# A change to a kernel

A Trainium2 kernel in raw Bass. Each change is traced through the code before it is run; then its result is given, and at the end why.

## The inputs

From the reference program:

~~~python
D_MODEL = 1024
BATCH = 1
SEQ = 512
DEPTH = 2
N_MEM = 256
EPS = 1e-6
SC_WIDTH = D_MODEL // 2
SC_GROUPS = 8
CONV_K = 3
POOL_WIDTH = D_MODEL // 2
POOL_WINDOWS = (2, 4, 8, 16)
POOL_GROUP = POOL_WIDTH // len(POOL_WINDOWS)
EVEN_IN = 3 * SC_WIDTH + POOL_WIDTH
EVEN_MIX = SC_WIDTH + POOL_WIDTH
ML_HEADS = 4
ML_HEAD_DIM = 128
ML_WIDTH = ML_HEADS * ML_HEAD_DIM
ML_CHUNK = 64
MLA_HEADS = 8
QK_NOPE = 64
QK_ROPE = 32
V_DIM = 64
Q_LORA = 384
KV_LORA = 256
MLA_WIDTH = MLA_HEADS * V_DIM
Q_BLOCK = 128
ROPE_THETA = 10000.0
ODD_SIZES = (ML_WIDTH, ML_WIDTH, ML_WIDTH, ML_WIDTH, 2 * ML_HEADS, Q_LORA, KV_LORA, QK_ROPE)
ODD_SPLIT = tuple(int(v) for v in np.cumsum(ODD_SIZES)[:-1])
ODD_IN = sum(ODD_SIZES)
ODD_MIX = ML_WIDTH + MLA_WIDTH
XA_HEADS = 4
XA_HEAD_DIM = 128
XA_WIDTH = XA_HEADS * XA_HEAD_DIM
FFN_HIDDEN = ((8 * D_MODEL + 3 * 256 - 1) // (3 * 256)) * 256
N_EVEN = (DEPTH + 1) // 2
N_ODD = DEPTH // 2
D_MIX = D_MODEL
N_DIRS = 2
DN_HEADS = 4
DN_DK = 128
def setup_inputs(seed=0):
    out = dict(first_inputs(seed))
    for name, value in second_inputs(seed + 1).items():
        if name != "x":
            out[name + "_2"] = value
    return out
def setup_inputs(seed=0):
    import zlib
    import numpy as np
    out = dict(_drawn_inputs(seed))
    spreads = {}
    factors = {'norm_xattn_g': 4.639,
     'mem_norm_g': 3.179,
     'od_q_norm_g': 8.0,
     'od_kv_norm_g': 6.548,
     'ffn1_norm_2': 3.444,
     'dn_norm_2': 19.439,
     'hy_f_freq_2': 8.0,
     'hy_norm_2': 13.217,
     'ffn2_norm_2': 5.882,
     'final_norm_2': 8.42}
    for name, (base, spread) in spreads.items():
        noise = np.random.default_rng([zlib.crc32(name.encode()), seed]).standard_normal(out[name].shape)
        drawn = base * np.exp(spread * noise) if base else spread * noise
        out[name] = __import__('jax').numpy.asarray(drawn.astype(out[name].dtype))
    for name, factor in factors.items():
        out[name] = (out[name] * factor).astype(out[name].dtype)
    return out
~~~

## The kernel

This version passes the check below. Parts that the changes do not touch are left out, as marked.

~~~python
from contextlib import ExitStack
import numpy as np
import concourse.bass as bass
from concourse import mybir
ALU = mybir.AluOpType
ACT = mybir.ActivationFunctionType
AX = mybir.AxisListType
F32 = mybir.dt.float32
F32R = mybir.dt.float32r
P = 128
S = 512
TC = S // P
# ... lines 13 to 22 left out
NEG = -1e30
# ... lines 24 to 28 left out
class Stage:
    def __init__(self, kind, name="", gain="", src="", dest="", out="", chunks=0, n=0, c0=0, d0=0, k0=0,
                 nb=0, kc=0, upb=1, bpu=1, scale=1.0, layer=0, step=0, half=False, whole=False, first=0, hold=False):
# ... lines 32 to 35 left out
        self.out, self.scale = out, scale
# ... lines 37 to 40 left out
        self.layer, self.step = layer, step
# ... lines 42 to 51 left out
def ffn(name, norm, scale):
    return [Stage("norm", gain=norm, src="X", c0=0, d0=0, chunks=KD),
            linear(name + "_gu", KF, KD, out="ffn"),
            linear(name + "_down", D // 256, KF, upb=3, out="resid", scale=scale, src="hid")]
def cross_attention(layer):
    return [Stage("mem", gain=f"mem{layer}", chunks=KD),
# ... lines 58 to 62 left out
            linear(f"xo{layer}", 4, 4, bpu=2, out="resid", scale=1.0, src="h")]
def schedule():
    stages = []
    stages += [Stage("norm", gain="mix0", src="X", c0=0, d0=0, chunks=KD), linear("ev_in", 8, KD, out="even"),
               Stage("even", chunks=8), linear("ev_out", 4, KD, out="resid", scale=1.0, src="h")]
    stages += cross_attention(0) + ffn("ffn0", "ffn0", 1.0)
    stages += [Stage("norm", gain="mix1", src="X", c0=0, d0=0, chunks=KD),
# ... lines 70 to 74 left out
               linear("od_out", 4, KD, out="resid", scale=1.0, src="h", whole=True)]
    stages += cross_attention(1) + ffn("ffn1", "ffn1", 1.0)
    for l in range(2):
        stages += ffn(f"b{l}f1", f"ffn1n{l}", 0.5)
        stages += [Stage("norm", gain=f"mixn{l}", src="X", c0=0, d0=0, chunks=KD),
# ... lines 80 to 92 left out
                   linear(f"b{l}out", 4, KD, out="resid", scale=1.0, src="h", whole=True)]
# ... lines 94 to 305 left out
def const2_columns():
    i = np.arange(P)
    negs = [np.where(i[None, :] < i[:, None], NEG, 0.0), np.where(i[None, :] > i[:, None], NEG, 0.0)]
    slow, fast = np.log(1e-2) / 1.5, np.log(1e-2) / 0.3
    deltas = np.abs(np.linspace(slow, fast, 512, dtype=np.float32)).astype(np.float64)
    parts = {"negs": np.concatenate(negs, 1), "triT": i[:, None] >= i[None, :],
# ... lines 312 to 362 left out
def build(nc, wall, xT, memT, params, consts, pos, poolw, params2, consts2, feats, decays, mats, filters, out):
# ... lines 364 to 369 left out
    with ctx:
# ... lines 371 to 415 left out
        RS = place("RS", [P, S], at=(nc.sbuf_usable_end - 4 * S) // 32 * 32 - 4 * S)
# ... lines 417 to 436 left out
        XS = put("XS", [P, 2, 3, TC])
# ... lines 438 to 447 left out
        MS = place("MS", [P, 3, TC], at=put.at[0] + 4 * 2 * S)
        COS = place("COS", [P, S], at=put.at[0])
        SIN = place("SIN", [P, S], at=put.at[0] + 4 * S)
        RS_OD = VM[:, 0, :]
# ... lines 452 to 468 left out
        ident4 = ident.unsqueeze(1).to_broadcast([P, TC, P])
# ... lines 470 to 476 left out
        ACC = ctx.enter_context(nc.psum_tensor("ACC", [P, 4, S], F32))
        MIX = ctx.enter_context(nc.psum_tensor("MIX", [P, 4, S], F32))
# ... lines 479 to 557 left out
        cv_done = sem("cv_done")
# ... lines 559 to 570 left out
        dn_gb = sem("dn_gb")
# ... lines 572 to 574 left out
        dn_dg = sem("dn_dg")
        dn_dt = sem("dn_dt")
# ... lines 577 to 695 left out
        negs = CON2[:, ccol2["negs"][0]:ccol2["negs"][0] + 2 * P].rearrange("p (d n) -> p d n", d=2)
# ... lines 697 to 704 left out
        DT = put("DT", [P, 4, 2, TC, P])
        G16 = put("G16", [P, TC, 16])
        GT = put("GT", [P, 11, 2, TC, 4])
        GL = put("GL", [P, 7, TC, 8])
# ... lines 709 to 763 left out
        def _(sp):
# ... lines 765 to 780 left out
            for st in stages:
                if st.kind == "delta":
                    L = st.layer
                    for h in range(4):
                        sp.wait_ge(dn_at, 4 * L + h + 1)
                        for b in range(4):
                            rows = slice(32 * b, 32 * b + 32)
                            for d in range(2):
                                sp.dma_start(blocks_in.rearrange("(d b h c) r x -> d b h r c x", d=2, b=4, h=4)[d, b, h],
                                             DT[rows, h, d, :, rows]).then_inc(blocks_sent, 16)
# ... lines 791 to 809 left out
        def _(pool):
# ... lines 811 to 815 left out
            for st in stages:
# ... lines 817 to 823 left out
                if st.kind == "delta":
                    l = st.layer
                    pool.wait_ge(block_done, st.b0)
                    pool.dma_start(FWK[:].rearrange("p a b c d -> p (a b c d)"), mats[:, 0:2048]).then_inc(kf_fwd, 16)
                    pool.wait_ge(kf_grown, 2 * l + 2)
                    pool.memset(BX[:], 0.0)
# ... lines 830 to 841 stand in the diff
                            pool.wait_ge(kf_sp, 4 * l + 2)
                            pool.memset(XIT[:, 1], 0.0).then_inc(dn_zero, 1)
                        pool.wait_ge(kf_ev, 8 * l + n + 1)
                        pool.dma_start(spectra[o, :, fc, 2 * i:2 * i + 2], (SQ, T)[i][:]).then_inc(kf_out[i], 16)
                    pool.wait_ge(kf_fd, 8 * l + 8)
                    for i in range(2):
# ... lines 848 to 856 left out
                if st.kind == "net" and st.step == 0:
# ... lines 858 to 871 left out
                    pool.tensor_tensor(WF[64:P, :, 0, :], WF[64:P, :, 0, :], grow[64:P].unsqueeze(1).to_broadcast([64, 2, S]), ALU.mult)\
# ... lines 873 to 876 left out
        def _(pe):
# ... lines 878 to 983 left out
            def joined_opening(st, norm):
                def products(j, ms, ks):
                    bank, slot = 2 * ((st.b0 + j) % 2), (st.u0 + j) % 2
                    for k in ks:
                        for m in ms:
                            c0 = (2 * k + m) * P
                            last = three(ACC[:, bank + m, :], WH[slot][:, c0:c0 + P], WL[slot][:, c0:c0 + P], HH[:, k, :], HL[:, k, :],
                                         k == 0, k == KD - 1)
                    return last
# ... lines 993 to 995 left out
                products(0, range(2), range(4))
# ... lines 997 to 999 left out
                products(1, [0], range(4))
                late_scale(norm)
                products(1, [1], range(4))
                for c in range(4):
                    pe.wait_ge(h_ready, norm.h0 + c + 1)
                    last = products(0, range(2), [4 + c])
                last.then_inc(unit_done, 1)
                products(1, range(2), range(4, 8)).then_inc(unit_done, 1)
            def cells_opening(st):
                cell = st.hall - 4
                def products(j, ms, ks):
                    bank, slot = 2 * ((st.b0 + j) % 2), (st.u0 + j) % 2
                    for k in ks:
                        for m in ms:
                            c0 = (2 * k + m) * P
                            last = three(ACC[:, bank + m, :], WH[slot][:, c0:c0 + P], WL[slot][:, c0:c0 + P], HH[:, k, :], HL[:, k, :],
                                         k == 4, k == 3)
                    return last
# ... lines 1018 to 1020 left out
                products(0, range(2), [4])
                head_squares(3)
                products(0, range(2), range(5, 8))
                pe.wait_ge(w_lo, st.u0 + 2)
                products(1, [1 - last_sums], range(4, 8))
# ... lines 1026 to 1028 left out
                products(1, [last_sums], range(4, 8))
                for k in range(4):
                    pe.wait_ge(h_ready, cell + k + 1)
                    last = products(0, range(2), [k])
                last.then_inc(unit_done, 1)
                products(1, range(2), range(4)).then_inc(unit_done, 1)
# ... lines 1035 to 1113 left out
            def pe_xattn(st):
# ... lines 1115 to 1124 left out
                def turn(h):
                    pe.wait_ge(xs_probs, o + h + 1)
                    if h >= 1:
                        pe.wait_ge(xs_copied, o + h)
                    for mc in range(MC):
                        for tc in range(TC):
                            mm = pe.transpose(MIX[:, mc, tc * P:tc * P + P],
                                              XP[:, h % 2, tc, mc * P:mc * P + P], ident)
                    mm.then_inc(xs_turned, 1)
# ... lines 1134 to 1144 left out
                turn(0)
                scores(3)
                turn(1)
                output(0)
                turn(2)
                output(1)
                turn(3)
                output(2)
                output(3)
            def pe_prep(st):
# ... lines 1155 to 1171 left out
                if st.step == 5:
# ... lines 1173 to 1176 left out
                    g8 = GL[:, 3]
# ... lines 1178 to 1180 left out
            def pe_delta(st):
                L = st.layer
                g8 = GL[:, 3]
                pe.wait_ge(block_done, st.b0)
                pe.wait_ge(dn_kn, 4 * L + 4)
                def sums_of_g(h):
# ... lines 1187 to 1193 stand in the diff
                                           tri if d == 0 else triT, start=True, stop=True)
                    mm.then_inc(dn_gb, 1)
                def products(h):
                    if h:
                        pe.wait_ge(dn_at, 4 * L + h)
                    for c in range(TC):
                        cs = slice(c * P, c * P + P)
                        mm = pe.matmul(ACC[:, 2 + c // 2, 256 * (c % 2):256 * (c % 2) + 256], DQ[:, 4 + h, cs],
                                       DQ[:, h:h + 5:4, cs], start=True, stop=True)
                    mm.then_inc(dn_kq, 1)
                def turn(h):
                    if h == 0:
                        pe.wait_ge(silu_done, 2 * L + 2)
                    else:
                        pe.wait_ge(dn_kv, 4 * L + h)
                    for c in range(TC):
                        pe.transpose(MIX[:, 0, c * P:c * P + P], DQ[:, 4 + h, c * P:c * P + P], ident)
                        mm = pe.transpose(MIX[:, 1, c * P:c * P + P], DQ[:, 8 + h, c * P:c * P + P], ident)
                    mm.then_inc(dn_tok, 1)
# ... lines 1213 to 1217 left out
                def left(p, a, lev):
# ... lines 1219 to 1226 left out
                    for c in range(TC):
                        for d in range(2):
                            for near, far in joined(d, lev):
                                mm = pe.matmul(ACC[far, 2 * a + d, columns(c, near)], DT[near, h, d, c, far], XI[near, d, TC * h + c, near],
# ... lines 1231 to 1304 left out
                                           stop=(s == TC - 1), skip_group_check=True)
                    if s == TC - 1:
                        mm.then_inc(dn_o, 1)
                def filters_made(o, q):
                    p, kc = q // 2, q % 2
                    bank = (ACC[:, 0:2], MIX[:, 2:4], MIX[:, 0:2], ACC[:, 2:4])[q]
                    if o:
# ... lines 1312 to 1318 stand in the diff
                        pe.wait_ge(dn_at, 4 * L + 4)
                    first = 1 + p + 2 * P * kc
                    for k in range(2):
                        mm = pe.matmul(bank[:, k, :], HD[:, first:first + 2 * P - 1:2], WF[:, o, k, :], start=True, stop=True)
                    mm.then_inc(kf_f, 1)
                def filter_spectrum(o, fc):
# ... lines 1325 to 1338 left out
                sums_of_g(1)
                turn(0)
                products(0)
                sums_of_g(2)
                turn(1)
                products(1)
# ... lines 1345 to 1357 stand in the diff
                pe.wait_ge(kf_fwd, 16 * (L + 1))
                for o in range(2):
                    for fc in range(2):
                        filter_spectrum(o, fc)
                pe.wait_ge(kf_ev, 8 * L + 6)
                keep_clock(ACC[:, 0, :], 12)
# ... lines 1364 to 1505 left out
            def pe_mla(st):
# ... lines 1507 to 1527 left out
                def turn(h):
                    pe.wait_ge(ma_probs, h + 1)
                    if h:
                        pe.wait_ge(ma_copied, 3 * h)
                    for kcs in ((0,), (1, 3), (2,)):
                        if kcs == (2,):
                            pe.wait_ge(ma_copied, 3 * h + 1)
                        for kc in kcs:
                            for tc in range(kc, TC):
                                mm = pe.transpose(causal_turned(kc)[:, (tc - kc) * P:(tc - kc) * P + P], MP[:, tc, kc * P:kc * P + P], ident)
                        mm.then_inc(ma_turned, 1)
# ... lines 1539 to 1550 left out
                turn(0)
                for h in range(1, 8):
                    if h < 7:
                        scores(h + 1)
                    turn(h)
                    output(h - 1)
                output(7)
            def pe_mlstm(st):
                pe.wait_ge(ma_copied, 24)
                pe.wait_ge(ml_acts, 3)
                def head(h):
                    if h:
                        pe.wait_ge(ml_decay, h)
                    pe.matmul(MIX[:, 0, :], ident[64:68, 64 + h:65 + h].to_broadcast([4, P]), FROW, start=True, stop=True)
                    pe.matmul(MIX[:, 1, :], ident[64:68, 64 + h:65 + h].to_broadcast([4, P]), FROW, start=True, stop=False)
# ... lines 1566 to 1573 left out
                def sums(h):
# ... lines 1575 to 1589 left out
                for h in range(3):
                    head(h + 1)
                    sums(h)
# ... lines 1593 to 1595 left out
                sums(3)
# ... lines 1597 to 1617 left out
        def _(act):
# ... lines 1619 to 1627 left out
            def act_linear(st):
                def period(i):
                    for j in in_period(st, i):
# ... lines 1631 to 1677 left out
                        if st.out in ("conv5", "conv3"):
                            act.wait_ge(block_done, b + 1)
                            for m in range(2):
                                ch = i * 4 + (2 * (st.first + j) + m)
                                dst = DEST[st.dest][:, bass.ds(ch, 1), :].rearrange("p a n -> p (a n)")
                                if st.out == "conv5":
                                    a = act.activation(dst, CVT[:, j, m, :], ACT.Copy,
                                                       scale=PAR2[:, bass.ds(ch + (pcol[f"conv5{st.layer}"][0] + 24), 1)])
                                else:
                                    a = act.activation(dst, CVT[:, j, m, :], ACT.Identity,
                                                       scale=PAR2[:, bass.ds(ch + (pcol[f"conv3{st.layer}"][0] + 12), 1)],
                                                       bias=PAR2[:, bass.ds(ch + pcol[f"conv3b{st.layer}"][0], 1)])
# ... lines 1690 to 1704 left out
            def late_hi(st, first, end):
# ... lines 1706 to 1712 left out
                for c in range(first, end):
# ... lines 1714 to 1720 left out
                    act.activation(HH[:, slot_of(st, c), :], X[:, c, :], ACT.Copy, scale=gain_of(st, c)).then_inc(h_hi, 1)
# ... lines 1722 to 1746 left out
            def act_root(st):
                act.wait_ge(sq_used, st.su0 + (1 if st.paired else st.n))
                act.activation(RN[:, 0, :], MIX[:, 0, 0:TC], ACT.Sqrt, bias=EPSC[:], scale=1.0 / (P * st.n)).then_inc(root_ready, 1)
# ... lines 1750 to 1780 left out
            def act_xattn(st):
                o = st.nth * XH
                def exponents(h):
# ... lines 1784 to 1786 left out
                    for tc in range(TC):
                        src = ACC[:, 2 * (h % 2):2 * (h % 2) + 2, :].rearrange("p a (b n) -> p (a b) n", b=2)[:, tc]
                        a = act.activation(XP[:, h % 2, tc, :], src, ACT.Exp, bias=XS[:, h % 2, 0, tc:tc + 1],
                                           scale=float(P) ** -0.5, accum_out=XS[:, h % 2, 1, tc:tc + 1])
# ... lines 1791 to 1810 left out
            def gate_softplus():
                act.wait_ge(ml_gates, 1)
                step(act.activation(GROW, GROW, ACT.Exp, scale=-1.0))
                act.activation(GROW, GROW, ACT.Ln, bias=ONES[64:68, 0:1]).then_inc(ml_acts, 1)
# ... lines 1815 to 1820 left out
            def latent_roots():
                act.wait_ge(sq_used, latent.su0 + 1)
                act.activation(RN[:, 0, :], MIX[:, 0, 0:TC], ACT.Sqrt, bias=EPSC[:], scale=1.0 / (3 * P))
                act.activation(RN[:, 5, :], MIX[:, 0, TC:2 * TC], ACT.Sqrt, bias=EPSC[:], scale=1.0 / (2 * P)).then_inc(root_ready, 1)
# ... lines 1825 to 1834 left out
            def memory_root():
                act.wait_ge(mem_pe, 1)
                act.activation(RN[:, 0, 0:MC], MIX[:, 0, 0:MC], ACT.Sqrt, bias=EPSC[:], scale=1.0 / D).then_inc(mem_act, 1)
            def act_silu_qk(st):
                act.wait_ge(cv_done, 12 * st.nth + 6)
# ... lines 1840 to 1842 left out
            def act_prep(st):
# ... lines 1844 to 1852 left out
                if st.step == 3:
# ... lines 1854 to 1856 left out
                    act.activation(GL[:, 0], G16[:, :, 0:8], ACT.Sigmoid)
                    act.activation(GL[:, 2], GL[:, 1], ACT.Exp, scale=-1.0)
                    act.activation(GL[:, 4, 0, :], PAR2[:, pcol[f"alog{L}"][0]:pcol[f"alog{L}"][0] + 8], ACT.Exp).then_inc(dn_ge, 1)
                    act.wait_ge(dn_ge, 4 * L + 2)
                    act.activation(GL[:, 6], GL[:, 0], ACT.Ln)
                    act.activation(GL[:, 5], GL[:, 2], ACT.Ln, bias=ONES[:, 0:1]).then_inc(dn_ge, 1)
# ... lines 1863 to 1867 left out
                if st.step == 5:
                    act.wait_ge(dn_gc, 2 * L + 2)
                    for k in range(3):
                        a = act.activation(GT[:, 3 + k], GT[:, k], ACT.Exp)
                    a.then_inc(dn_ge, 1)
            def act_delta(st):
                L = st.layer
                act.wait_ge(block_done, st.b0)
                EG = GT[:, 3]
# ... lines 1877 to 1884 stand in the diff
                    act.activation(T[:, h % 2, :], sums[:, 1, :], ACT.Exp).then_inc(dn_e1, 1)
                def copy_tokens(h):
                    o = 4 * L + h
                    act.wait_ge(dn_tok, o + 1)
                    act.wait_ge(dn_kq, o + 1)
                    act.activation(DQ[:, 4 + h:9 + h:4, :], MIX[:, 0:2, :], ACT.Copy).then_inc(dn_kv, 1)
                def grown_keys(p, a):
# ... lines 1892 to 1896 left out
                    for d in range(2):
                        for c in range(TC):
                            k = act.activation(KG[:, a, d, c, :], DQ[:, 4 + h, c * P:c * P + P], ACT.Copy, scale=EG[:, d, c, h:h + 1])
# ... lines 1900 to 1903 left out
                def copy_keys(p, a):
                    act.wait_ge(dn_uw, 4 * L + 2 * p + a + 1)
                    act.activation(WT[:, 2 * p + a].rearrange("p d c n -> p d (c n)"), ACC[:, 2 * a:2 * a + 2, :], ACT.Copy,
                                   scale=-1.0).then_inc(dn_wt, 1)
# ... lines 1908 to 2015 left out
            def key_roped():
                act.wait_ge(rope_done, 1)
                act.activation(KM[64:96, :, :], SQ[0:32, 0, :].unsqueeze(1).to_broadcast([32, 8, S]), ACT.Copy).then_inc(rope_act, 1)
# ... lines 2019 to 2023 left out
            def act_mla(st):
                act.wait_ge(ml_columns, 1)
                act.activation(LA[:].rearrange("p a b -> p (a b)"), MIX[:, 3, 0:16], ACT.Copy)
                act.activation(LN0[:], MIX[:, 3, 16:32], ACT.Exp).then_inc(ml_acts, 1)
                for h in range(8):
# ... lines 2029 to 2035 left out
                    for tc in (1, 3, 2, 0):
                        a = act.activation(MP[:, tc, 0:P * (tc + 1)], causal_scores(h)[tc], ACT.Exp, bias=MS[:, 0, tc:tc + 1],
                                           scale=96.0 ** -0.5, accum_out=MS[:, 1, tc:tc + 1])
# ... lines 2039 to 2055 left out
            def act_mlstm(st):
                act.wait_ge(ml_acts, 3)
                for h in range(4):
# ... lines 2059 to 2061 left out
                    for kc in range(TC):
                        a, n = COFF[kc], S - kc * P
                        d = act.activation(LE[:, a:a + P], MIX[:, 1, kc * P:kc * P + P], ACT.Exp, bias=LA[:, kc, h:h + 1])
                        if n > P:
                            act.activation(LE[:, a + P:a + n], MIX[:, 0, (kc + 1) * P:S], ACT.Exp, bias=LA[:, kc, h:h + 1])
# ... lines 2067 to 2093 left out
        def _(v):
            step = Steps(v, dve_step)
            fin = Steps(v, fin_step)
            def split_lo(n, add, i, st=None):
                v.wait_ge(w_hi, n + add + 1)
                cols = unit_columns(n, add, st)
                v.tensor_tensor(WL[n % 2][:, 0:cols], RAW[n % 2][:, 0:cols], WH[n % 2][:, 0:cols], ALU.subtract).then_inc(w_lo, 1)
            def dve_linear(st):
                per = {"ffn": 2, "even": 7, "conv5": 14, "conv3": 6}.get(st.out, 0)
                n0 = step.n + st.opens
                scale = RS_OD if st.name[:3] == "od_" else RS[:]
                scale2 = scale.unsqueeze(1).to_broadcast([P, 2, S])
# ... lines 2106 to 2115 left out
                def period(i):
                    if not (st.opens and isinstance(i, int) and i == 0) and not unrolled(st):
                        step.n = i * per + n0
                    for j in in_period(st, i):
# ... lines 2120 to 2143 left out
                        if st.opens and isinstance(i, int) and i == j == 0:
                            split_lo(st.u0 + 2, 0, i)
                            v.wait_ge(scale_ready, st.norm.nrm + 1)
                            step(v.tensor_copy(scale, MIX[:, 1, :]))
                        two = ACC[:, 2 * pair:2 * pair + 2, :]
                        off = i * (2 * st.bpu) + (j + (st.first if st.out == "fm" else 0))
                        if st.out in ("conv5", "conv3"):
# ... lines 2151 to 2158 left out
                            for k in taps:
                                for m in range(2):
# ... lines 2161 to 2167 left out
                                    if k == taps[-1] and m == 1:
                                        tap.then_inc(cv_done, 1)
                                    else:
                                        step(tap)
                            v.wait_ge(cv_done, cv)
                        elif st.out == "fm" and st.half and isinstance(off, int) and off == st.nb - 1:
                            v.tensor_tensor(DEST[st.dest][:, 2 * off, :], two[:, 0, :], scale, ALU.mult).then_inc(block_done, 1)
# ... lines 2175 to 2191 left out
                        elif st.out == "tm" and st.scaled:
                            v.tensor_tensor(DEST[st.dest][:, :, bass.ds(off * 256, 256)],
                                            two.rearrange("p a (b n) -> p (a b) n", b=2),
                                            RN[:, 4, :].unsqueeze(2).to_broadcast([P, TC, 256]), ALU.mult).then_inc(block_done, 1)
# ... lines 2196 to 2203 left out
                        elif st.out == "resid":
                            x2 = X[:, bass.ds(off * 2, 2), :]
                            v.scalar_tensor_tensor(x2, two, st.scale, x2, ALU.mult, ALU.add).then_inc(block_done, 1)
# ... lines 2207 to 2213 left out
                        elif st.out == "ffn":
                            f = i * 2 + (st.ffn * KF + j)
                            v.tensor_tensor(SG[:], two[:, 0, :], scale, ALU.mult).then_inc(gate_ready, 1)
                            if not (isinstance(i, int) and f < 2):
                                v.wait_ge(hid_ready, f - 1)
                            v.tensor_tensor(T[:, j, :], two[:, 1, :], scale, ALU.mult).then_inc(block_done, 1)
# ... lines 2220 to 2224 left out
                            v.tensor_tensor(HIDL[:, bass.ds(off, 1), :], T[:, j:j + 1, :], HIDH[:, bass.ds(off, 1), :],
                                            ALU.subtract).then_inc(hid_ready, 1)
# ... lines 2227 to 2229 left out
                        elif st.out == "even" and j == 0:
                            v.wait_ge(ev_gc, i + 1)
                            v.tensor_tensor(EV_U[:], two[:, 1, :], scale, ALU.mult).then_inc(block_done, 1)
                            v.wait_ge(block_done, b + 1)
                            step(v.tensor_tensor(EV_U[:], EV_U[:], EV_GC[:], ALU.mult))
                            step(v.tensor_tensor(EV_U[:], EV_U[:], scale, ALU.mult))
# ... lines 2236 to 2239 left out
                            if i == 3:
                                v.wait_ge(mem_pe, 2)
                                v.tensor_tensor(MEM[:], MEM[:], MIX[:, 1, 0:M_MEM].unsqueeze(1).to_broadcast([P, KD, M_MEM]), ALU.mult)\
                                    .then_inc(mem_dve, 1)
                                v.wait_ge(mem_dve, 3)
                        elif st.out == "even":
                            ya, one = EV_YA[:, bass.ds(i, 1), :], scale.unsqueeze(1)
                            step(v.tensor_tensor(ya, two[:, 0:1, :], one, ALU.mult))
                            step(v.tensor_tensor(ya, ya, EV_CV[:].unsqueeze(1), ALU.mult))
# ... lines 2249 to 2260 left out
            def chunks(h0, n, produce, dests, width=S):
                for c in range(n + 1):
# ... lines 2263 to 2266 left out
                    if c:
                        v.wait_ge(h_hi, h0 + c)
                        v.tensor_tensor(HL[:, dests[c - 1], 0:width], T[:, (h0 + c - 1) % 2, 0:width],
                                        HH[:, dests[c - 1], 0:width], ALU.subtract).then_inc(h_ready, 1)
# ... lines 2271 to 2286 left out
            def dve_diag(st):
# ... lines 2288 to 2302 left out
                v.tensor_tensor(DIAG.rearrange("p (a b) -> p a b", a=TC), ident4,
                                total.unsqueeze(2).to_broadcast([P, TC, P]), ALU.mult).then_inc(diag_ready, 1)
# ... lines 2305 to 2307 left out
            def late_chunks(st, first, end):
                for c in range(first, end):
                    if st.b0 == 0 and c == 2:
                        v.wait_ge(w_hi, 1)
                        v.tensor_tensor(WL[0][:, 8 * P:], RAW[0][:, 8 * P:], WH[0][:, 8 * P:], ALU.subtract).then_inc(w_lo, 1)
# ... lines 2313 to 2315 left out
                    v.scalar_tensor_tensor(HL[:, slot_of(st, c), :], X[:, c, :], gain_of(st, c), HH[:, slot_of(st, c), :], ALU.mult, ALU.subtract)\
# ... lines 2317 to 2322 left out
            def fused_scales():
# ... lines 2324 to 2326 left out
                v.tensor_tensor(T[:, 1, :].rearrange("p (a b) -> p a b", a=TC), ident4,
                                RN[:, 4, :].unsqueeze(2).to_broadcast([P, TC, P]), ALU.mult)
# ... lines 2329 to 2363 left out
            def pooled_values(at):
# ... lines 2365 to 2373 left out
                step(v.scalar_tensor_tensor(EV_PD[:, at, 16:S], src[:, 16:S], 1.0 / w, EV_XB[:, at, 16:S], ALU.mult, ALU.subtract))
                step(v.tensor_tensor(EV_PD[:, at, 0:16], src[:, 0:16], CON[:, cnt0:cnt0 + 16], ALU.mult))
                v.tensor_tensor(EV_PD[:, at, 0:16], EV_PD[:, at, 0:16], EV_XB[:, at, 0:16], ALU.subtract).then_inc(pooled, 1)
            def gate_inputs():
                bias = pcol["gbias"][0]
                v.wait_ge(sq_used, latent.su0 + 1)
                step(v.tensor_scalar(FROW, FROW, PAR[64:68, bias:bias + 1], None, ALU.add))
                v.scalar_tensor_tensor(GROW, FROW, -1.0, FROW, ALU.mult, ALU.max).then_inc(ml_gates, 1)
                v.tensor_scalar(IROW, OZ[32:36, 5, :], PAR[32:36, bias:bias + 1], None, ALU.add)
            def gate_rows():
                v.wait_ge(ml_acts, 1)
                step(v.scalar_tensor_tensor(FROW, FROW, 0.0, GROW, ALU.min, ALU.subtract))
                step(v.tensor_tensor_scan(GROW, FROW, FROW, 0.0, ALU.add, ALU.min))
                step(v.tensor_tensor(IROW, IROW, GROW, ALU.subtract))
                step(v.tensor_tensor_scan(FROW, IROW, IROW, 0.0, ALU.max, ALU.max))
                step(v.scalar_tensor_tensor(GROW, GROW, -1.0, FROW, ALU.mult, ALU.subtract))
# ... lines 2390 to 2395 left out
            def latent_diagonals():
                v.wait_ge(root_ready, latent.nrm + 1)
                v.wait_ge(sq_added, latent.sa0 + 1)
                for part, root in ((0, 0), (1, 5)):
                    inverse_root(MIX[:, 0, TC * part:TC * part + TC], RN[:, root, :], TC, P * (3 - part))
                    d = v.tensor_tensor(T[:, part, :].rearrange("p (a b) -> p a b", a=TC), ident4,
                                        RN[:, 4, :].unsqueeze(2).to_broadcast([P, TC, P]), ALU.mult)
# ... lines 2403 to 2411 left out
            def dve_latent(st):
                for c in range(5):
                    v.wait_ge(h_hi, st.h0 + c + 1)
                    v.tensor_tensor(HL[:, c, :], OZ[:, c, :], HH[:, c, :], ALU.subtract).then_inc(h_ready, 1)
                v.tensor_copy(RN[:, 5, 0:1], EPSC[:]).then_inc(t_ready, 5)
            def memory_diagonal():
                v.wait_ge(mem_act, 2)
                inverse_root(MIX[:, 0, 0:MC], RN[:, 0, 0:MC], MC, D)
                v.tensor_tensor(DIAG[:, 0:M_MEM].rearrange("p (a b) -> p a b", a=MC), ident4[:, 0:MC],
                                RN[:, 4, 0:MC].unsqueeze(2).to_broadcast([P, MC, P]), ALU.mult).then_inc(mem_dve, 1)
            def dve_even(st):
                v.wait_ge(block_done, st.b0)
                def lo(c):
                    v.wait_ge(h_hi, st.h0 + c + 1)
                    src = EV_YA[:, c, :] if c < 4 else T[:, (st.h0 + c) % 2, :]
                    v.tensor_tensor(HL[:, c, :], src, HH[:, c, :], ALU.subtract).then_inc(h_ready, 1)
# ... lines 2428 to 2442 left out
            def dve_xattn(st):
# ... lines 2444 to 2452 left out
                def probs(h):
                    v.wait_ge(xs_exp, o + h + 1)
                    step(v.reciprocal(XS[:, h % 2, 2, :], XS[:, h % 2, 1, :]))
                    v.tensor_tensor(XP[:, h % 2], XP[:, h % 2], XS[:, h % 2, 2, :].unsqueeze(2).to_broadcast([P, TC, M_MEM]),
# ... lines 2457 to 2461 left out
                def lo(c):
                    v.wait_ge(h_hi, st.h0 + c + 1)
                    v.tensor_tensor(HL[:, c, :], T[:, (st.h0 + c) % 2, :], HH[:, c, :], ALU.subtract).then_inc(h_ready, 1)
# ... lines 2465 to 2479 left out
            def dve_rope(st):
# ... lines 2481 to 2484 left out
                for dst, quarter in [((2, 0.0), (3, 0.25))[st.step]]:
                    step(v.tensor_scalar(ANG[:, 1, :], ANG[:, 0, :], TURN, quarter, ALU.mult, ALU.add))
                    step(v.tensor_scalar(ANG[:, 1, :], ANG[:, 1, :], ROUND, None, ALU.add))
                    step(v.tensor_scalar(ANG[:, 1, :], ANG[:, 1, :], ROUND, None, ALU.subtract))
# ... lines 2489 to 2506 left out
            def dve_mla(st):
# ... lines 2508 to 2525 left out
                def pair_lo(c):
                    v.wait_ge(h_hi, st.h0 + c + 1)
                    v.tensor_tensor(HL[:, 4 + c, :], T[:, (st.h0 + c) % 2, :], HH[:, 4 + c, :], ALU.subtract).then_inc(h_ready, 1)
# ... lines 2529 to 2540 left out
            def dve_mlstm(st):
                v4 = lambda ap: ap.rearrange("p (a b) -> p a b", a=TC)
                v.wait_ge(ml_acts, 3)
                def statistics(part, heads):
                    v.wait_ge(ml_ssq, heads[-1] + 1)
                    cols = lambda k: cell_columns(k, heads)
                    sums = head_sums(heads[0])
                    den = sums[:, 0:16].rearrange("p (h c) -> p c h", c=TC)[:, :, heads[0]:heads[-1] + 1]
                    ssq = sums[:, 256:272].rearrange("p (h c) -> p c h", c=TC)[:, :, heads[0]:heads[-1] + 1]
# ... lines 2550 to 2559 left out
                def diagonal(h):
# ... lines 2561 to 2563 left out
                    v.tensor_tensor(LE[:, 512 * (h % 2):512 * (h % 2) + 512].rearrange("p (a b) -> p a b", a=TC), ident4,
                                    col.to_broadcast([P, TC, P]), ALU.mult).then_inc(ml_diag, 1)
# ... lines 2566 to 2593 left out
            def out_head(st, h):
# ... lines 2595 to 2599 left out
                v.tensor_tensor(HL[:, h, :], T[:, (st.h0 + h) % 2, :], HH[:, h, :], ALU.subtract).then_inc(h_ready, 1)
            def dve_prep(st):
                L = st.layer
                al = G16[:, :, 8:16]
                if st.step == 2:
# ... lines 2605 to 2608 left out
                    dtb = PAR2[:, pcol[f"dtb{L}"][0]:pcol[f"dtb{L}"][0] + 8].unsqueeze(1).to_broadcast([P, TC, 8])
                    step(v.tensor_tensor(G16[:, :, 8:16], G16[:, :, 8:16], dtb, ALU.add))
                    v.scalar_tensor_tensor(GL[:, 1], al, -1.0, al, ALU.mult, ALU.max).then_inc(dn_gv, 1)
                if st.step == 3:
# ... lines 2613 to 2615 left out
                    for h in range(4):
                        v.tensor_tensor(KN[h].rearrange("p (a b) -> p a b", a=TC), ident4,
                                        RQ[:, 4, 16 + 4 * h:20 + 4 * h].unsqueeze(2).to_broadcast([P, TC, P]), ALU.mult)\
                            .then_inc(dn_diag, 1)
                if st.step == 4:
                    v.wait_ge(dn_gv, 2 * L + 1)
                    v.wait_ge(dn_ge, 4 * L + 3)
                    step(v.scalar_tensor_tensor(GL[:, 3], al, 0.0, GL[:, 5], ALU.max, ALU.add))
                    v.scalar_tensor_tensor(GL[:, 3], GL[:, 3], -1.0, GL[:, 4, 0, :].unsqueeze(1).to_broadcast([P, TC, 8]),
# ... lines 2625 to 2628 left out
                if st.step == 5:
                    v.wait_ge(dn_scale, 8 * L + 4)
                    v.tensor_tensor(DQ[:, 7, :], DQ[:, 7, :], MIX[:, 0, :], ALU.mult).then_inc(dn_kn, 1)
                    v.wait_ge(dn_gc, 2 * L + 1)
                    dch = lambda ap: ap.rearrange("p c (d h) -> p d c h", d=2)
                    gsum = dch(MIX[:, 3, 96:128].rearrange("p (c g) -> p c g", c=TC))
                    for d in range(2):
                        step(v.tensor_copy(GT[:, 0, d], MIX[:, 3, 64 + 16 * d:80 + 16 * d].rearrange("p (c h) -> p c h", c=TC)))
                        step(v.tensor_copy(GT[:, 2, d], gsum[:, d]))
                        step(v.tensor_copy(GT[:, 6, d], dch(GL[:, 0])[:, d]))
                    step(v.tensor_tensor(GT[:, 1], GT[:, 2], GT[:, 0], ALU.subtract))
                    for d in range(2):
                        a = v.tensor_tensor(GT[:, 8, d], GT[:, 0, d], dch(GL[:, 6])[:, d], ALU.subtract)
                    a.then_inc(dn_gc, 1)
            def dve_delta(st):
# ... lines 2644 to 2660 stand in the diff
                def decayed_filters(o, q):
                    bank = (ACC[:, 0:2], MIX[:, 2:4], MIX[:, 0:2], ACC[:, 2:4])[q]
                    v.wait_ge(kf_f, 8 * L + 4 * o + q + 1)
                    if o == 0:
                        v.tensor_tensor(FS0[:, :, q, :], bank, DEC[:, q:q + 1, :].to_broadcast([P, 2, S]), ALU.mult).then_inc(kf_fd, 1)
                    else:
                        v.tensor_tensor(FS1[:, q, :], bank[:, 0, :], DEC[:, q, :], ALU.mult)
                        v.tensor_tensor((FS1A, FS1B)[q // 2][:, q % 2, :], bank[:, 1, :], DEC[:, q, :], ALU.mult).then_inc(kf_fd, 1)
                def solve_blocks():
# ... lines 2670 to 2672 left out
                    for j in range(31):
                        m, n = 31 - j, j + 1
                        tmp = BT[:, 0:m * n].rearrange("p (m n) -> p m n", m=m)
                        step(v.tensor_tensor(tmp, BA[:, j + 1:32, j:j + 1].to_broadcast([P, m, n]),
                                             BX[:, j:j + 1, 0:n].to_broadcast([P, m, n]), ALU.mult))
                        done = v.tensor_tensor(BX[:, j + 1:32, 0:n], BX[:, j + 1:32, 0:n], tmp, ALU.subtract)
# ... lines 2679 to 2711 left out
                spread = lambda k, p, s: GT[:, k, :, s, 2 * p:2 * p + 2].unsqueeze(3).to_broadcast([P, 2, 2, P])
# ... lines 2713 to 2719 left out
                def next_state(p, s):
                    if s:
                        step(v.tensor_tensor(pairs(STE), pairs(ST[:, (s - 1) % 2]), spread(10, p, s), ALU.mult))
                    v.wait_ge(dn_upd, 6 * L + 3 * p + s + 1)
                    up = MIX[:, 1, :].rearrange("p (b n) -> p b n", b=4)
                    if s == 0:
                        v.tensor_copy(ST[:, 0], up).then_inc(dn_s, 1)
# ... lines 2727 to 2738 stand in the diff
                step(v.tensor_copy(GT[:, 10, 1], EL[:, 1, ::-1]))
                v.wait_ge(side_landed, filters_in(L))
                for q in range(4):
                    decayed_filters(0, q)
                for q in range(4):
                    decayed_filters(1, q)
# ... lines 2745 to 2765 left out
                def norm_sums(p, sums):
                    w = slice(8 * p, 8 * p + 8)
                    v.wait_ge(dn_ssq, 5 * L + 3 + 2 * p)
                    step(v.tensor_tensor(WO[:, 3, w], WO[:, 3, w], sums, ALU.mult))
                    v.tensor_scalar(WO[:, 0, w], WO[:, 3, w], 1.0 / P, EPS, ALU.mult, ALU.add).then_inc(dn_var, 1)
                def norm_scale(p):
# ... lines 2772 to 2776 left out
                    for h in (2 * p, 2 * p + 1):
                        v.tensor_tensor(DQ[:, h, :].rearrange("p (c n) -> p c n", c=TC), ident4,
                                        WO[:, 4, 4 * h:4 * h + 4].unsqueeze(2).to_broadcast([P, TC, P]), ALU.mult).then_inc(dn_diag, 1)
                def gated(h, scale):
                    v.wait_ge(dn_scale, 8 * L + 4 + h + 1)
                    o = DQ[:, 8 + h, :]
                    step(v.scalar_tensor_tensor(o, o, par(f"dnn{L}"), scale, ALU.mult, ALU.mult))
                    v.tensor_tensor(o, o, DZ[:, h, :], ALU.mult).then_inc(t_ready, 1)
                def low(h):
                    v.wait_ge(h_hi, st.h0 + h + 1)
                    v.tensor_tensor(HL[:, h, :], DQ[:, 8 + h, :], HH[:, h, :], ALU.subtract).then_inc(h_ready, 1)
# ... lines 2788 to 2814 left out
            def filter_differences(o, fc):
                return v.tensor_tensor(KS[:, fc, 1:4:2, :], KR[o][:, fc, 0:4:2, :], KR[o][:, fc, 1:4:2, :], ALU.subtract)
            def dve_net(st):
# ... lines 2818 to 2825 left out
                step(v.tensor_scalar(b, b, ROUND, None, ALU.subtract))
# ... lines 2827 to 2830 left out
            def dve_hyena(st):
                L = st.layer
                def combine(n, fc):
# ... lines 2834 to 2837 left out
                    v.tensor_tensor(ZS[:, fc, 1:4:2, :], bank[:, 0:4:2, :], T[:], ALU.subtract).then_inc(hy_spd, 1)
                    v.wait_ge(hy_spd, 2 * n + fc + 1)
                def multiply(n, fc):
                    for half in range(2):
# ... lines 2842 to 2846 left out
                        step(v.tensor_tensor(y[:, 0:2], pt[:, 0:2], pt[:, 2:4], ALU.subtract))
# ... lines 2848 to 2850 left out
                        v.tensor_tensor(z[:, 2:4], y[:, 0:4:2], y[:, 1:4:2], ALU.subtract).then_inc(hy_a, 1)
# ... lines 2852 to 2883 left out
            v.tensor_tensor(WL[0][:, 0:8 * P], RAW[0][:, 0:8 * P], WH[0][:, 0:8 * P], ALU.subtract).then_inc(half_lo, 1)
# ... lines 2885 to 2915 left out
~~~

## The check

Each version is built for the chip and then run in the instruction-level simulator with its race detector on. The run must end, and the outputs must be finite and agree with the reference within bounds. A version can fail by a data race, a semaphore race, a deadlock, NaN or inf, wrong values, a read of memory that it has not written, or a refusal by the build. The simulator fills memory that was never written with NaN and refuses most reads of bytes that still belong to an earlier tile.

## Change 1, to the kernel above

~~~diff
--- before.py
+++ after.py
@@ -830,12 +830,25 @@
                     pool.memset(XI[:, 0], 0.0).then_inc(dn_zero, 1)
                     pool.wait_ge(dn_zero, 3 * l + 1)
                     pool.memset(BX[:].rearrange("p r x -> p (r x)")[:, 0:1024:33], 1.0).then_inc(dn_zero, 1)
-                    for h in range(4):
+                    def masked(h):
+                        pool.wait_ge(dn_dt, 4 * l + h + 1)
+                        pool.affine_select(DT[:, h, 0], DT[:, h, 0], [[0, TC], [1, P]], ALU.is_ge, 0.0, base=0, channel_multiplier=-1)
+                        m = pool.affine_select(DT[:, h, 1], DT[:, h, 1], [[0, TC], [-1, P]], ALU.is_ge, 0.0, base=0, channel_multiplier=1)
+                        m.then_inc(dn_dg, 1)
+                    def decayed_queries(h):
                         pool.wait_ge(dn_e1, 4 * l + h + 1)
                         pool.tensor_tensor(E1[:, h, :], E1[:, h, :], DQ[:, h, :], ALU.mult).then_inc(dn_qe, 1)
                         pool.wait_ge(dn_kq, 4 * l + h + 1)
                         pool.wait_ge(dn_qe, 8 * l + 2 * h + 1)
                         pool.tensor_tensor(DQ[:, h, :], DQ[:, h, :], T[:, h % 2, :], ALU.mult).then_inc(dn_qe, 1)
+                    masked(0)
+                    masked(1)
+                    decayed_queries(0)
+                    masked(2)
+                    decayed_queries(1)
+                    masked(3)
+                    decayed_queries(2)
+                    decayed_queries(3)
                     for n in range(8):
                         o, fc, i = n // 4, n // 2 % 2, n % 2
                         if n == 4:
@@ -1187,7 +1200,6 @@
                     to = ACC[:, 0:2] if h % 2 == 0 else MIX[:, 2:4]
                     if h >= 2:
                         pe.wait_ge(dn_e1, 4 * L + h - 1)
-                        pe.wait_ge(dn_dg, 4 * L + h - 1)
                     for d in range(2):
                         for c in range(TC):
                             mm = pe.matmul(to[:, d, c * P:c * P + P], g8[:, c, 4 * d + h:4 * d + h + 1].to_broadcast([P, P]),
@@ -1312,7 +1324,6 @@
                         pe.wait_ge(kf_fd, 8 * L + q + 1)
                     elif q < 2:
                         pe.wait_ge(dn_e1, 4 * L + 3 + q)
-                        pe.wait_ge(dn_dg, 4 * L + 3 + q)
                     elif q == 2:
                         pe.wait_ge(dn_kv, 4 * L + 4)
                     else:
@@ -1345,13 +1356,12 @@
                 sums_of_g(3)
                 turn(2)
                 products(2)
+                turn(3)
+                products(3)
                 pe.wait_ge(hy_sin, 3 * L + 3)
                 pe.wait_ge(hy_zero, L + 1)
                 pe.wait_ge(kf_grown, 2 * L + 2)
-                filters_made(0, 0)
-                turn(3)
-                products(3)
-                for q in (1, 2, 3):
+                for q in range(4):
                     filters_made(0, q)
                 for q in range(4):
                     filters_made(1, q)
@@ -1877,8 +1887,15 @@
                 def decays(h):
                     o = 4 * L + h
                     sums = ACC[:, 0:2] if h % 2 == 0 else MIX[:, 2:4]
-                    act.wait_ge(dn_dg, o + 1)
-                    act.activation(DT[:, h], DT[:, h], ACT.Exp).then_inc(dn_dt, 1)
+                    act.wait_ge(dn_gb, o + 1)
+                    if h == 1:
+                        act.wait_ge(cv_done, 12 * L + 12)
+                    for d in range(2):
+                        for c in range(TC):
+                            e = act.activation(DT[:, h, d, c, :], sums[:, d, c * P:c * P + P], ACT.Relu, bias=GT[:, 8, d, c, h:h + 1],
+                                               scale=-1.0)
+                    step(e)
+                    act.activation(DT[:, h], DT[:, h], ACT.Exp, scale=-1.0).then_inc(dn_dt, 1)
                     if h >= 2:
                         act.wait_ge(dn_qe, 2 * (o - 1))
                     act.activation(E1[:, h, :], sums[:, 0, :], ACT.Exp)
@@ -2644,17 +2661,10 @@
                 L = st.layer
                 v.wait_ge(dn_gc, 2 * L + 2)
                 v.wait_ge(dn_ge, 4 * L + 4)
-                GB, ELG, EL, BETA = GT[:, 8], GT[:, 4], GT[:, 5], GT[:, 6]
-                over = lambda tab, h: tab[:, :, :, h:h + 1].to_broadcast([P, 2, TC, P])
-                both = lambda ap: ap.rearrange("p d (c n) -> p d c n", c=TC)
+                ELG, EL, BETA = GT[:, 4], GT[:, 5], GT[:, 6]
                 kq = ACC[:, 2:4, :].rearrange("p a (b s n) -> p (a b) s n", b=2, s=2)
-                def differences(h):
-                    sums = ACC[:, 0:2, :] if h % 2 == 0 else MIX[:, 2:4, :]
-                    v.wait_ge(dn_gb, 4 * L + h + 1)
-                    step(v.tensor_tensor(DT[:, h], both(sums), over(GB, h), ALU.subtract))
-                    v.tensor_tensor(DT[:, h], DT[:, h], negs.unsqueeze(2).to_broadcast([P, 2, TC, P]), ALU.min).then_inc(dn_dg, 1)
                 def matrices(h):
-                    v.wait_ge(dn_dt, 4 * L + h + 1)
+                    v.wait_ge(dn_dg, 4 * L + h + 1)
                     v.wait_ge(dn_kq, 4 * L + h + 1)
                     step(v.tensor_tensor(AT[:, h], DT[:, h], kq[:, :, 0, :].unsqueeze(1).to_broadcast([P, 2, TC, P]), ALU.mult))
                     v.tensor_tensor(DT[:, h], DT[:, h], kq[:, :, 1, :].unsqueeze(1).to_broadcast([P, 2, TC, P]), ALU.mult).then_inc(dn_at, 1)
@@ -2727,12 +2737,8 @@
                     else:
                         v.tensor_tensor(ST[:, s % 2], STE, up, ALU.add).then_inc(dn_s, 1)
                     v.wait_ge(dn_s, 6 * L + 3 * p + s + 1)
-                differences(0)
-                differences(1)
                 for h in range(4):
                     matrices(h)
-                    if h < 2:
-                        differences(h + 2)
                 v.tensor_tensor(GT[:, 9, 0], BETA[:, 0], ELG[:, 0], ALU.mult)
                 v.tensor_tensor(GT[:, 9, 1], BETA[:, 1, ::-1], ELG[:, 1, ::-1], ALU.mult)
                 v.tensor_copy(GT[:, 10, 0], EL[:, 0])
~~~

### Trace

1. The hunks, in order.
- Pool, delta stage: adds `masked(h)` (waits `dn_dt`, two `affine_select` on `DT[:, h, d]` in SBUF, increments `dn_dg`); the old loop body becomes `decayed_queries(h)`, interleaved with it.
- PE `sums_of_g`: drops the wait on `dn_dg` before `ACC[:, 0:2]` or `MIX[:, 2:4]` is rewritten.
- PE `filters_made`: drops the wait on `dn_dg` for q < 2.
- PE order: `turn(3)`, `products(3)` move ahead of `filters_made(0, 0)`.
- ACT `decays`: waits `dn_gb` (and `cv_done` for h = 1), writes `DT` by eight Relu activations from PSUM with bias `GT[:, 8, d, c, h]`, `step(e)`, then Exp with scale -1.
- DVE: `differences` is removed; `matrices` waits `dn_dg` in place of `dn_dt`.
- DVE order: the calls of `differences` go.

2. Counts. `dn_dg` gets one increment per head from Pool, four per layer, as `differences` gave; `matrices` waits 4L+h+1. `dn_dt` gets one per head from ACT, and Pool waits 4l+h+1. For L = 1, h = 3 both are 8, the final value. Each has one producer, so every wait has one possible meeting increment.

3. Waits that leave with `differences`. Explicitly only `dn_gb`, which ACT takes over. Implicitly, ACT's old wait on `dn_dg` inherited the head of `dve_delta`: `v.wait_ge(dn_gc, 2 * L + 2)` and `v.wait_ge(dn_ge, 4 * L + 4)`. Does ACT's new read of `GT[:, 8]` follow DVE's write? That write is `a = v.tensor_tensor(GT[:, 8, d], ...)` with `a.then_inc(dn_gc, 1)` on the d = 1 instruction. ACT in `act_prep` step 5 runs `act.wait_ge(dn_gc, 2 * L + 2)`, earlier on its own queue, which is the same value DVE used for this data. The d = 0 write carries no increment of its own; the Trainium skill ("PSUM — Partial Sum Buffer") states that the VectorE queue is strict FIFO, and DVE's old read rested on the same increment. That wait closes the question.

4. Is `DT` free when ACT first writes it? Formerly DVE made the first write, after all its earlier work. `DT` is allotted by `put`, and the lines that say what else shares those bytes are left out. ACT waits `block_done` at `st.b0`, `dn_gb` at o+1, and `dn_gc` from step 3, which DVE raises as its last printed prep instruction. For h = 1 it adds `cv_done` at 12L+12, the last of twelve convolution increments per layer (`act_silu_qk` waits 12·nth+6). For h = 0 no such wait is added; heads 2 and 3 come after the h = 1 wait. Whether `DT[:, 0]` overlaps a buffer still read by another engine cannot be decided from the printed lines. PE's `dn_gb` follows `pe.wait_ge(dn_kn, 4 * L + 4)` and `block_done`, so most earlier DVE work is already behind it.

5. PSUM reuse in `sums_of_g`. h = 2 rewrites `ACC[:, 0:2]` after `dn_e1` ≥ 4L+1; h = 3 rewrites `MIX[:, 2:4]` after `dn_e1` ≥ 4L+2. ACT is now the only reader of `sums`: the Relus are fenced by `step(e)`, then `E1` reads bank 0 of the pair and `T` reads bank 1 with `then_inc(dn_e1, 1)`, the last instruction of `decays(h)`. The Relu reads are complete before that increment. `filters_made(0, 0)` writes `ACC[:, 0:2]` after `dn_e1` ≥ 4L+3 (head 2), and q = 1 writes `MIX[:, 2:4]` after 4L+4 (head 3). Both dropped waits guarded a DVE read that no longer exists.

6. Bank sharing. ACT reads ACC banks 0–1 or MIX banks 2–3; DVE's `matrices` reads `kq` in ACC banks 2–3; `turn` writes MIX banks 0–1. No two of these three accesses meet in one bank. `filters_made(0, 2)` waits `dn_kv` 4L+4 and q = 3 waits `dn_at` 4L+4, unchanged.

7. Deadlock. The call order in `act_delta` is left out. Chain for head 0: `dn_gb` 1 → `dn_dt` 1 → `masked(0)` → `dn_dg` 1; `matrices(0)` also needs `dn_kq` 1 from `products(0)`, after `turn(0)`. Pool's `masked(1)` needs `decays(1)`, which has no `dn_qe` wait. In `decays(2)` the `dn_dt` increment stands before `act.wait_ge(dn_qe, 2 * (o - 1))` = 2 for L = 0, given by `decayed_queries(0)`, which Pool runs before `masked(2)`. `decays(3)` raises `dn_dt` 4, then needs `dn_qe` 4 from `decayed_queries(1)`, placed before `masked(3)`; it needs `dn_e1` 2 and `dn_kq` 2. `products(1)` needs `dn_at` 1, available through `masked(0)`. `products(3)` needs `dn_at` 3, through `masked(2)`. `turn(3)` needs `dn_kv` 3 from `copy_tokens(2)`, as before.

8. A new dependency: `dn_at` now passes through Pool's head, `block_done`, `kf_grown` ≥ 2l+2 and the `dn_zero` wait. Could `kf_grown` depend on delta work? Pool already waited on it before the `dn_qe` increments that `decays(2)` needed, so it came before the later heads in the old order. PE now runs `products(1)` behind it, and `kf_grown` is raised in lines left out, near the `net` stage work on `WF` that `filters_made` consumes. Nothing printed makes it wait on the delta stage. Moving `turn(3)` earlier only removes waits in front of it.

9. Operands. Relu with a `[P, 1]` SBUF bias, PSUM input of 128 columns and SBUF output is the form of `act_mlstm`. The Trainium skill ("ScalarE: Activation LUTs") states that relu is in every table set. `affine_select` works on `DT` in SBUF, legal for GpSimd; shape `[P, 4, 128]` matches `[[0, TC], [1, P]]`. Its two calls touch disjoint halves. `step` is used on ACT in `gate_softplus`; its definition there is left out. An extra four steps per layer matter only if a loop resets the count by formula, which is printed for DVE only, where the removed steps lie outside `dve_linear` and `n0 = step.n + st.opens` follows the running count.

10. Ordering on `DT`. Relu → `step(e)` → Exp in place → `dn_dt` → selects → `dn_dg` on the second select → DVE. The first select has no increment; each Q7 core handles its own 16 partitions in order, and the second instruction completes only when all cores finish it. The SP DMA reads after `dn_at`.

11. Values. Old: exp(min(s − GB, negs)), where `negs[p, 0, n]` is NEG for n < p and 0 otherwise. New: exp(−relu(GB − s)) = exp(min(s − GB, 0)), at most 1, so no overflow. For d = 0 the select keeps n − p ≥ 0 and fills 0.0; for d = 1 it keeps p − n ≥ 0, while `negs[p, 1, n]` is NEG for n > p. Both masks agree, diagonal included, and exp(−1e30) = 0 equals the fill.

12. Weighing. No fault follows from the printed lines. The riskiest new access is ACT's first write of `DT[:, h]` and its read of `GT[:, 8]`, covered by `act.wait_ge(dn_gc, 2 * L + 2)`, `act.wait_ge(dn_gb, o + 1)` and the `cv_done` wait. The remaining possibility is a race on aliased `DT` bytes in unprinted lines. The version is expected to pass.

Verdict before the run: it passes the check (chance of passing: 74 in 100).

### Result

The version passed the check.

## Why change 1 passed

A near version produced NaN or inf:

~~~text
NonfiniteError: dt.float32@MIX_set+1024:[[2048, 128], [1, 128]]_acted has 1063 nonfinite elements, 6.488037109375%
~~~

From that version to this one:

~~~diff
--- before.py
+++ after.py
@@ -1893,6 +1893,8 @@
                     for d in range(2):
                         for c in range(TC):
-                            e = act.activation(DT[:, h, d, c, :], sums[:, d, c * P:c * P + P], ACT.Exp, bias=GT[:, 8, d, c, h:h + 1])
-                    e.then_inc(dn_dt, 1)
+                            e = act.activation(DT[:, h, d, c, :], sums[:, d, c * P:c * P + P], ACT.Relu, bias=GT[:, 8, d, c, h:h + 1],
+                                               scale=-1.0)
+                    step(e)
+                    act.activation(DT[:, h], DT[:, h], ACT.Exp, scale=-1.0).then_inc(dn_dt, 1)
                     if h >= 2:
                         act.wait_ge(dn_qe, 2 * (o - 1))
@@ -2654,5 +2656,5 @@
                     step(v.tensor_tensor(GT[:, 1], GT[:, 2], GT[:, 0], ALU.subtract))
                     for d in range(2):
-                        a = v.tensor_tensor(GT[:, 8, d], dch(GL[:, 6])[:, d], GT[:, 0, d], ALU.subtract)
+                        a = v.tensor_tensor(GT[:, 8, d], GT[:, 0, d], dch(GL[:, 6])[:, d], ALU.subtract)
                     a.then_inc(dn_gc, 1)
             def dve_delta(st):
~~~

The riskiest place is the exponent of the decay matrix. The sums cover the whole 128 × 128 block, and Pool's `affine_select` clears the unwanted triangle only after ACT has run. The near version took `ACT.Exp` of `sums` plus `GT[:, 8]` (there `GL[:, 6]` minus `GT[:, 0, d]`) with no bound. In the triangle to be masked, the difference of cumulative sums of the negative gate `GL[:, 3]` is positive, so fp32 exp overflows before any mask. The message fits: an activation result read from `MIX` over 128 columns, with 1063 of 16384 elements (6.488%) nonfinite; likely an odd head, whose `sums` is `MIX[:, 2:4]`.

The rule comes from the message: a nonfinite activation result fails the run even if a later instruction overwrites it. The old kernel was protected by `ALU.min` against `negs` before Exp. This version runs `ACT.Relu` with `scale=-1.0` and the reversed subtraction `GT[:, 0, d]` minus `GL[:, 6]`, then `ACT.Exp, scale=-1.0`: exp(−relu(GB − s)) = exp(min(s − GB, 0)), at most 1. `step(e)` orders the in-place Exp after the Relu writes. Whether the fill of 0.0 would have hidden the infinities on a chip is not run.

The trace in hindsight. Step 11 decided it: it derived exp(min(s − GB, 0)) ≤ 1 and matched both selects to `negs`, exactly the bound the near version lacked. Steps 4, 7, 8 and 9 rested on left-out lines: the aliasing of `DT`, the call order in `act_delta`, the source of `kf_grown`, and ACT's `step`. The run settles these for the simulator: no race on `DT`, no deadlock. Step 10's ordering of the two selects rested on per-core order, which the pass does not prove for the chip.

To carry over. When a triangular mask moves from before an Exp to after it, check that the exponent is still bounded in the entries that will be masked; here the Relu with scale −1 supplies, by a clamp at 0, the bound that `ALU.min` with `negs` used to give (there −1e30 in the masked entries).
